# A change to a kernel

A Trainium2 kernel in raw Bass for eight cores. Each change is traced through the code before it is run; then its result is given, and at the end why.

## The inputs

From the reference program:

~~~python
D_MODEL = 1024
BATCH = 8
SEQ = 2048
DEPTH = 4
FOX_HEAD_DIM = 64
FOX_WIDTH = D_MODEL // 2
N_FOX_HEADS = FOX_WIDTH // FOX_HEAD_DIM
CONV_WIDTH = D_MODEL // 2
CONV_KERNEL = 3
N_MEM_HEADS = 4
MEM_HEAD_DIM = 128
MEM_WIDTH = N_MEM_HEADS * MEM_HEAD_DIM
MEM_TOKENS = 256
D_FF = -(-(8 * D_MODEL) // (3 * 256)) * 256
Q_BLOCK = 128
EPS = 1e-6
IN_SPLITS = (FOX_WIDTH, FOX_WIDTH, FOX_WIDTH, N_FOX_HEADS, CONV_WIDTH, CONV_WIDTH, CONV_WIDTH, D_MODEL, D_MODEL)
IN_WIDTH = sum(IN_SPLITS)
kernel_name = "fox_shortconv_gated_hybrid"
def setup_inputs(seed: int = 0) -> dict:
    key = jax.random.key(seed)
    ks = jax.random.split(key, 24)
    L, D = DEPTH, D_MODEL
    def w(k, shape, fan_in):
        return jax.random.normal(k, shape, jnp.float32) * (fan_in ** -0.5)
    def gain(k, shape):
        return 1.0 + 0.05 * jax.random.normal(k, shape, jnp.float32)
    return {
        "x": jax.random.normal(ks[0], (BATCH, SEQ, D), jnp.float32),
        "mem": jax.random.normal(ks[1], (BATCH, MEM_TOKENS, D), jnp.float32),
        "norm_mix": gain(ks[2], (L, D)),
        "w_in": w(ks[3], (L, D, IN_WIDTH), D),
        "b_f": 2.0 + 0.5 * jax.random.normal(ks[4], (L, N_FOX_HEADS), jnp.float32),
        "q_gain": gain(ks[5], (L, FOX_HEAD_DIM)),
        "k_gain": gain(ks[6], (L, FOX_HEAD_DIM)),
        "conv_w": w(ks[7], (L, CONV_KERNEL, CONV_WIDTH), CONV_KERNEL),
        "w_up_a": w(ks[8], (L, FOX_WIDTH, D), FOX_WIDTH),
        "w_up_b": w(ks[9], (L, CONV_WIDTH, D), CONV_WIDTH),
        "w_o": w(ks[10], (L, D, D), 2 * D),
        "norm_mem_q": gain(ks[11], (L, D)),
        "norm_mem_kv": gain(ks[12], (L, D)),
        "w_cq": w(ks[13], (L, D, MEM_WIDTH), D),
        "w_ckv": w(ks[14], (L, D, 2 * MEM_WIDTH), D),
        "cq_gain": gain(ks[15], (L, MEM_HEAD_DIM)),
        "ck_gain": gain(ks[16], (L, MEM_HEAD_DIM)),
        "w_co": w(ks[17], (L, MEM_WIDTH, D), MEM_WIDTH),
        "norm_ffn": gain(ks[18], (L, D)),
        "w_gu": w(ks[19], (L, D, 2 * D_FF), D),
        "w_down": w(ks[20], (L, D_FF, D), D_FF),
    }
~~~

## The kernel

This version passes the check below. Parts that the changes do not touch are left out, as marked.

~~~python
import numpy as np
import ml_dtypes
from contextlib import ExitStack
import concourse.bass as bass
import concourse.mybir as mybir
from concourse.bass_utils import run_bass_kernel_spmd
F32 = mybir.dt.float32
BF16 = mybir.dt.bfloat16
AF = mybir.ActivationFunctionType
ALU = mybir.AluOpType
D = 1024
T = 2048
DEPTH = 4
NB = 8
MEMT = 256
DFF = 2816
NCH = DFF // 128
EPS = 1e-6
ENGS = ("pe", "act", "dve", "pool", "sp")
class Res:
    __slots__ = ("w", "r", "tw", "tr", "live")
    def __init__(self):
        self.w = None
        self.r = {}
        self.tw = 0.0
        self.tr = 0.0
        self.live = None
# ... lines 28 to 37 left out
    def key(self):
        return self.dma_sem if self.dma_sem is not None else self.eng
class Sched:
    def __init__(self):
        self.all = []
        self.dma_keys = []
        self.last_dma = {}
        self.dma_eng = {}
# ... lines 46 to 76 left out
    def emit(self, nc, es, final_waits=()):
# ... lines 78 to 110 left out
        for e in ENGS:
            sems[e] = es.enter_context(nc.semaphore("sem_" + e))
        for k in self.dma_keys:
            sems[k] = es.enter_context(nc.semaphore("dsem_" + k))
# ... lines 115 to 122 left out
        block = es.enter_context(nc.Block())
# ... lines 124 to 140 left out
class Tile:
    __slots__ = ("ap", "lo", "hi", "rs", "name")
    def __init__(self, ap, lo, hi, name):
        self.ap = ap
        self.lo = lo
        self.hi = hi
        self.rs = lo + hi
        self.name = name
class Pool:
    def __init__(self, items):
        self.free = list(items)
    def get(self):
        best = min(self.free, key=lambda t: max(max(r.tw, r.tr) for r in t.rs))
        self.free.remove(best)
        return best
    def put(self, t):
        self.free.append(t)
    def t_avail(self):
        return min(max(max(r.tw, r.tr) for r in t.rs) for t in self.free)
class U:
    __slots__ = ("eng", "ev", "rd", "take", "space")
    def __init__(self, eng, ev=(), rd=(), take=(), space=()):
        self.eng = eng
        self.ev = ev
        self.rd = rd
        self.take = take
        self.space = space
class Thread:
    __slots__ = ("gen", "prio", "u", "name", "group", "slack")
# ... lines 170 to 176 left out
def flat(xs):
    out = []
    for x in xs:
        if isinstance(x, Res):
            out.append(x)
        elif isinstance(x, Tile):
            out.extend(x.rs)
        else:
            out.extend(flat(x))
    return out
def _host_consts():
    cb = np.zeros((128, 12 * 128), np.float32)
    cb[:64, 0:64] = 1.0 / 64
    cb[64:, 64:128] = 1.0 / 64
    cb[:, 128:256] = 1.0 / 128
    cb[:, 256:384] = 1.0 / 1024
    cb[:, 384:512] = 1.0
    for h in range(8):
        base = 64 if h % 2 == 0 else 0
        q0 = 512 + (h // 2) * 128 + base
        k0 = 512 + (4 + h // 2) * 128 + base
        for j, r in enumerate((h, 32 + h, 64 + h)):
            cb[r, q0 + j] = -1.0
            cb[r, k0 + 3 + j] = 1.0
        for j in range(3):
            cb[96, q0 + 3 + j] = 1.0
            cb[96, k0 + j] = 1.0
    return cb.astype(ml_dtypes.bfloat16)
PV_GMIX, PV_GMQ, PV_GMKV, PV_GFFN = 0, 32, 64, 96
PV_QG, PV_KG, PV_CQG, PV_CKG = 128, 132, 136, 140
PV_CONV = 144
PV_BF = 192
PV_N = 196
def _host_pvec(inp):
    pv = np.zeros((128, PV_N), np.float32)
    p = np.arange(128)
    for l in range(DEPTH):
        for k in range(8):
            pv[:, PV_GMIX + l * 8 + k] = inp["norm_mix"][l, k * 128 + p]
            pv[:, PV_GMQ + l * 8 + k] = inp["norm_mem_q"][l, k * 128 + p]
            pv[:, PV_GMKV + l * 8 + k] = inp["norm_mem_kv"][l, k * 128 + p]
            pv[:, PV_GFFN + l * 8 + k] = inp["norm_ffn"][l, k * 128 + p]
        pv[:, PV_QG + l] = inp["q_gain"][l, p % 64]
        pv[:, PV_KG + l] = inp["k_gain"][l, p % 64]
        pv[:, PV_CQG + l] = inp["cq_gain"][l, p]
        pv[:, PV_CKG + l] = inp["ck_gain"][l, p]
        for i in range(3):
            for c in range(4):
                pv[:, PV_CONV + (l * 3 + i) * 4 + c] = inp["conv_w"][l, i, c * 128 + p]
        for base in (0, 32, 64):
            pv[base:base + 8, PV_BF + l] = inp["b_f"][l]
    return pv
P_Q, P_K, P_V, P_Z, P_GB, P_GC, P_GA, P_GBM = 0, 4, 8, 12, 16, 20, 24, 32
P_UP, P_WO, P_CQ, P_CK, P_CV, P_CO = 40, 48, 56, 60, 64, 68
P_G, P_U, P_DN = 72, 94, 116
P_N = 140
PARTS = ((0, 7), (7, 7), (14, 8))
def _host_weights(inp):
    wp = np.zeros((DEPTH, P_N, 128, 8, 128), np.float32)
    wf = np.zeros((DEPTH, 128, 8, 96), np.float32)
    def put(l, p, w, k0=0):
        k = w.shape[0] // 128
        n = w.shape[1] // 128
        wp[l, p:p + n, :, k0:k0 + k, :] = w.reshape(k, 128, n, 128).transpose(2, 1, 0, 3)
    for l in range(DEPTH):
        wi = inp["w_in"][l]
        put(l, P_Q, wi[:, 0:512])
        put(l, P_K, wi[:, 512:1024])
        put(l, P_V, wi[:, 1024:1536])
        put(l, P_Z, wi[:, 1544:2056])
        put(l, P_GB, wi[:, 2056:2568])
        put(l, P_GC, wi[:, 2568:3080])
        put(l, P_GA, wi[:, 3080:4104])
        put(l, P_GBM, wi[:, 4104:5128])
        put(l, P_UP, inp["w_up_a"][l])
        put(l, P_UP, inp["w_up_b"][l], 4)
        put(l, P_WO, inp["w_o"][l])
        put(l, P_CQ, inp["w_cq"][l])
        put(l, P_CK, inp["w_ckv"][l])
        co = inp["w_co"][l].reshape(4, 128, 4, 2, 128)
        wp[l, P_CO:P_CO + 4] = co.transpose(2, 1, 3, 0, 4).reshape(4, 128, 8, 128)
        put(l, P_G, inp["w_gu"][l][:, :DFF])
        put(l, P_U, inp["w_gu"][l][:, DFF:])
        for i, (c0, n) in enumerate(PARTS):
            put(l, P_DN + 8 * i, inp["w_down"][l][c0 * 128:(c0 + n) * 128])
        fw = wi[:, 1536:1544].reshape(8, 128, 8).transpose(1, 0, 2)
        for base in (0, 32, 64):
            wf[l, :, :, base:base + 8] = fw
    return wp.reshape(DEPTH, P_N, 128, 1024), wf.reshape(DEPTH, 128, 768)
B_KV = 0
NKV = 8
KVB = 3584
B_MG = 0
B_CO = 16384
B_QM = 24576
B_Q = 28672
NQ = 3
B_AO = B_Q + NQ * 2048
B_XT = B_AO + 8192
B_KM = B_XT + 4096
B_VM = B_KM + 2048
B_AT = B_VM + 2048
NAT = 16
B_WS = B_AT + NAT * 1024
NWS = 6
B_WF = B_WS + NWS * 2048
NWF = 4
RB_BYTES = B_WF + NWF * 2048
GR = 512
FFN_US = 226.0
MIX_US = (290.0, 345.0)
PACE = 0.85
NS = 2.0
KV_AT = (2, 3, 4, 5)
def build(nl=DEPTH):
    nc = bass.Bass("TRN2", target_bir_lowering=False)
    x_d = nc.dram_tensor("x", [128, 4, 8, 512], F32, kind="ExternalInput").ap()
    mem_d = nc.dram_tensor("mem", [128, 4, 512], F32, kind="ExternalInput").ap()
    cbf_d = nc.dram_tensor("cbf", [128, 12 * 128], BF16, kind="ExternalInput").ap()
    pv_d = nc.dram_tensor("pvec", [128, PV_N], F32, kind="ExternalInput").ap()
    wp_d = nc.dram_tensor("wp", [DEPTH, P_N, 128, 1024], F32, kind="ExternalInput").ap()
    wf_d = nc.dram_tensor("wf", [DEPTH, 128, 768], F32, kind="ExternalInput").ap()
    out_d = nc.dram_tensor("out", [128, 4, 8, 512], F32, kind="ExternalOutput").ap()
    mn_d = nc.dram_tensor("memn", [128, 4, 512], F32).ap()
    kv_d = nc.dram_tensor("kvs", [4, 2, 128, KVB // 2], BF16).ap()
    es = ExitStack()
    with es:
        def sb(name, shape, dt):
            return es.enter_context(nc.sbuf_tensor(name, shape, dt))
        hT = sb("hT", [128, 4, 8, 512], F32)
        uT = sb("uT", [128, 4, 8, 512], BF16)
        RB = sb("RB", [128, RB_BYTES // 2], BF16)
        cbf = sb("cbf_s", [128, 12 * 128], BF16)
        pv = sb("pv_s", [128, PV_N], F32)
        pv2 = sb("pv2_s", [128, 16], F32)
        wfr = sb("wfr", [128, 8, 96], BF16)
        sm_t = sb("small", [128, 16], F32)
        cc_t = sb("ccar", [128, 8], F32)
        sq_t = [sb(f"sq{i}", [128, 512], BF16) for i in range(3)]
        f32_t = [sb(f"f32_{i}", [128, 514], F32) for i in range(6)]
        pt_t = [sb(f"pt{i}", [128, 512], BF16) for i in range(4)]
        ps_t = [es.enter_context(nc.psum_tensor(f"ps{i}", [128, 512], F32)) for i in range(8)]
        S = Sched()
        clk = {e: 0.0 for e in ENGS}
        def one(t, name):
            return Tile(t, [Res()], [Res()], name)
        banks = Pool([Tile(t, [Res()], [], f"ps{i}") for i, t in enumerate(ps_t)])
        sqp = Pool([one(t, f"sq{i}") for i, t in enumerate(sq_t)])
        f32p = Pool([one(t, f"f32_{i}") for i, t in enumerate(f32_t)])
        ptp = Pool([one(t, f"pt{i}") for i, t in enumerate(pt_t)])
        grl = [Res() for _ in range(RB_BYTES // GR)]
        grh = [Res() for _ in range(RB_BYTES // GR)]
        H = [[one(hT[:, tb, k, :], f"h{k}_{tb}") for tb in range(4)] for k in range(8)]
        UT = [[one(uT[:, tb, k, :], f"u{k}_{tb}") for tb in range(4)] for k in range(8)]
        r_const, r_pv2, r_wfr, r_carry, r_mn = Res(), Res(), Res(), Res(), [Res() for _ in range(4)]
        r_cc = [Res() for _ in range(4)]
        r_kvd = [[Res() for _ in range(2)] for _ in range(4)]
        BD64 = cbf[:, 0:128]
        ONES128 = cbf[:, 128:256]
        ONESD = cbf[:, 256:384]
        ONE1 = cbf[:, 384:512]
        EPSC = pv2[:, 12:13]
        def pcol(c):
            return pv[:, c:c + 1]
        fired = set()
        threads = []
        def fire(*name):
            fired.add(name)
        cur = [None]
        spent = {}
        def spawn(gen, prio, name="", group=None, slack=0.06):
            was = cur[0]
            th = Thread(gen, prio, name, group if group is not None else was.group if was else None, slack)
            step(th)
            cur[0] = was
        def step(th):
            cur[0] = th
            try:
                th.u = next(th.gen)
                if th not in threads:
                    threads.append(th)
            except StopIteration:
                if th in threads:
                    threads.remove(th)
        def prio(th):
# ... lines 362 to 367 left out
            return 0.5 if done < PACE * lead else th.prio
        def room(off, n):
            return all(r.live is None for r in grl[off // GR:(off + n) // GR])
        def start_of(u):
# ... lines 372 to 388 left out
        def run():
            while threads:
# ... lines 391 to 406 left out
                step(pick)
        def tile(off, nbytes, name, shape=None, dt=None):
            g = slice(off // GR, (off + nbytes + GR - 1) // GR)
            t = Tile(None, grl[g], grh[g], name)
            for r in t.rs:
                assert r.live is None, (name, r.live)
                r.live = name
            ap = RB[:, off // 2:(off + nbytes) // 2]
            t.ap = ap
            return t
        def drop(t):
            for r in t.rs:
                assert r.live == t.name, (t.name, r.live)
                r.live = None
# ... lines 421 to 435 left out
        LAT = {"pe": 0.25, "act": 0.1, "dve": 0.1, "pool": 0.1, "sp": 0.1}
        def A(eng, meth, reads, writes, n=512, **kw):
            rs, ws = flat(reads), flat(writes)
            t = clk[eng]
            for r in rs:
                t = max(t, r.tw)
            for w in ws:
                t = max(t, w.tw if eng != "pe" else 0.0, w.tr)
            o = S.op(eng, (meth, kw), reads=rs, writes=ws)
            end = t + span_of(eng, meth, n, kw)
            if eng == "pe" and cur[0] is not None and cur[0].group is not None:
                g = cur[0].group
                spent[g] = spent.get(g, 0.0) + span_of(eng, meth, n, kw)
            clk[eng] = end
            for r in rs:
                r.tr = max(r.tr, end)
            for w in ws:
                w.tw = end + LAT[eng]
                w.tr = 0.0
            return o
        def DMA(eng, key, reads, writes, mb=0.5, **kw):
            rs, ws = flat(reads), flat(writes)
            t = clk[eng]
            for r in rs:
                t = max(t, r.tw)
            for w in ws:
                t = max(t, w.tw, w.tr)
            o = S.op(eng, ("dma_start", kw), reads=rs, writes=ws, dma_sem=key)
            clk[eng] = t + 0.9
            clk["dma"] = max(clk.get("dma", 0.0), t) + mb * 5.0
            for r in rs:
                r.tr = max(r.tr, clk["dma"] + 2.0)
            for w in ws:
                w.tw = clk["dma"] + 2.0
                w.tr = 0.0
            return o
        def mm(bank, out, lhsT, rhs, start, stop, reads, n=512):
            A("pe", "matmul", reads, [bank], n=n, out=out, lhsT=lhsT, rhs=rhs, start=start, stop=stop)
        def proj(bank, w, wap, acts, nk):
            for k in range(nk):
                mm(bank, bank.ap[:, :], wap(k), acts[k].ap, k == 0, k == nk - 1, [w, acts[k]])
        def ln_exp(src, reads, dst, scale, bias=None, p=slice(0, 128), n=512):
            kw = {} if bias is None else {"bias": bias}
            rd = reads if bias is None else list(reads) + [r_pv2]
            A("act", "activation", rd, [dst], n=n, out=dst.ap[p, 0:n], in_=src, func=AF.Ln, **({"scale": 1.0} if bias is not None else {}), **kw)
            A("act", "activation", [dst], [dst], n=n, out=dst.ap[p, 0:n], in_=dst.ap[p, 0:n], func=AF.Exp, scale=scale)
        slots = {}
        def load(key, p, off, nb=2048):
            t = tile(off, nb, f"w{key}_{p}")
            DMA("pool", f"w{off}", [], [t], mb=0.4 * nb / 2048, out=t.ap, in_=wp_d[key[0], p][:, 0:nb // 2])
# ... lines 486 to 488 left out
        def W(key, p):
            t = slots[key, p]
            return t, (lambda k: t.ap[:, k, :])
        def unload(key, p):
            drop(slots.pop((key, p)))
        def ring(seq, base, n):
            for i, (key, p, nb) in enumerate(seq):
                off = base + (i % n) * 2048
                yield U("pool", space=[(off, 2048)])
                load(key, p, off, nb)
        def mix_panels(key):
            seq = []
            for pr in range(4):
                seq += [P_K + pr, P_Q + pr, P_V + pr]
            for c in range(4):
                seq += [P_GC + c, P_Z + c, P_GB + c]
            for m in range(8):
                seq += [P_GA + m, P_UP + m, P_GBM + m]
                if key[1] == 0 and m in KV_AT:
                    h = 2 * KV_AT.index(m)
                    seq += [P_CK + h, P_CK + h + 1] if h < 4 else [P_CV + h - 4, P_CV + h - 3]
            seq += [P_WO + m for m in range(8)] + [P_CQ + h for h in range(4)] + [P_CO + i for i in range(4)]
            return [(key, p, 2048) for p in seq]
# ... lines 512 to 519 left out
        def ffn_panels(key):
            seq = []
            for what, part, i in ffn_pieces():
                if what == "gu":
                    seq += [(key, P_G + i, 2048), (key, P_U + i, 2048)]
                else:
                    seq.append((key, P_DN + 8 * part + i, PARTS[part][1] * 256))
            return seq
# ... lines 528 to 549 left out
        def sigmoid(bank, t):
            A("act", "activation", [bank], [t], out=t.ap[:, 0:512], in_=bank.ap[:, :], func=AF.Exp, scale=-1.0)
            A("act", "activation", [t, r_pv2], [t], out=t.ap[:, 0:512], in_=t.ap[:, 0:512], func=AF.Ln, bias=pv2[:, 13:14], scale=1.0)
            A("act", "activation", [t], [t], out=t.ap[:, 0:512], in_=t.ap[:, 0:512], func=AF.Exp, scale=-1.0)
        def resid(bank, m, tb):
            A("dve", "tensor_tensor", [bank, H[m][tb]], [H[m][tb]], out=H[m][tb].ap, in0=bank.ap[:, :], in1=H[m][tb].ap, op=ALU.add)
            banks.put(bank)
        class Blocks:
            def __init__(self):
                self.held = set()
            @property
            def free(self):
                return [b for b in range(NKV) if b not in self.held and room(B_KV + b * KVB, KVB)]
            def when(self, b):
                g = slice((B_KV + b * KVB) // GR, (B_KV + (b + 1) * KVB) // GR)
                return max(max(r.tw, r.tr) for r in grl[g] + grh[g])
            def get(self):
                b = min(self.free, key=self.when)
                self.held.add(b)
                return b
            def t_avail(self):
                return min(self.when(b) for b in self.free)
        kvb = Blocks()
        ct = {}
        kt, qt, vt, ao, co, mg = {}, {}, {}, {}, {}, {}
        nq = [0]
        def f_path(key, tb, first):
            l = key[0]
            u = [UT[k][tb] for k in range(8)]
            if first:
                yield U("pool", space=[(B_XT, 2048)])
                if key[1] == 0:
                    DMA("pool", "wf", [], [r_wfr], mb=0.3, out=wfr[:, :, :], in_=wf_d[l])
                for b in range(2):
                    ct[b] = tile(B_XT + b * 1024, 1024, f"ct{key}_{b}")
                    A("dve", "memset", [], [ct[b].hi], ap=ct[b].ap[64:128, :], constant=1.0)
            yield U("pe", ev=[("u1", l, tb)] + ([] if first else [("ct", l, tb - 1)]), rd=u + [r_wfr], take=[(banks, 1), (f32p, 2)])
            fb, t, cf = banks.get(), f32p.get(), f32p.get()
            for k in range(8):
                mm(fb, fb.ap[0:96, :], wfr[:, k, :], u[k].ap, k == 0, k == 7, [r_wfr, u[k]])
            A("act", "activation", [fb, r_pv2], [t], out=t.ap[0:96, 0:512], in_=fb.ap[0:96, :], func=AF.Exp, bias=pv2[0:96, 8 + l:9 + l], scale=-1.0)
            A("act", "activation", [t, r_pv2], [t], out=t.ap[0:96, 0:512], in_=t.ap[0:96, 0:512], func=AF.Ln, bias=pv2[0:96, 13:14], scale=1.0)
            banks.put(fb)
            init = 0.0 if tb == 0 else sm_t[0:96, tb - 1:tb]
            c = ct[tb % 2]
            A("dve", "tensor_tensor_scan", [t, r_carry], [cf], out=cf.ap[0:96, 0:512], data0=t.ap[0:96, 0:512], data1=t.ap[0:96, 0:512],
              initial=init, op0=ALU.add, op1=ALU.max)
            A("dve", "tensor_copy", [cf], [r_carry], n=1, out=sm_t[0:96, tb:tb + 1], in_=cf.ap[0:96, 511:512])
            for p in (96, 64, 32):
                A("dve", "tensor_copy", [cf], [c], n=260, out=c.ap[0:p, :], in_=cf.ap[0:p, 0:512])
                if p > 32:
                    A("dve", "tensor_tensor", [cf, c], [cf], out=cf.ap[0:p, 0:512], in0=cf.ap[0:p, 0:512], in1=c.ap[0:p, :], op=ALU.subtract)
            f32p.put(t)
            f32p.put(cf)
            fire("ct", l, tb)
        def block(key, pr, tb):
            b = kvb.get()
            off = B_KV + b * KVB
            kt[key, pr, tb] = [tile(off + hh * 1024, 1024, f"k{key}_{pr}_{hh}_{tb}") for hh in range(2)]
            vt[key, pr, tb] = tile(off + 2048, 1536, f"v{key}_{pr}_{tb}")
            kvb.held.discard(b)
            return RB[:, off // 2:(off + KVB) // 2]
        def qkv(key, pr, tb):
            l = key[0]
            wk, wka = W(key, P_K + pr)
            wq, wqa = W(key, P_Q + pr)
            wv, wva = W(key, P_V + pr)
            u = [UT[k][tb] for k in range(8)]
            qs = nq[0] % NQ
            nq[0] += 1
            st = {}
            def part_a(which, w, wa, sq):
                pb = banks.get()
                proj(pb, w, wa, u, 8)
                A("act", "activation", [pb], [sq], out=sq.ap[:, :], in_=pb.ap[:, :], func=AF.Square)
                st[which] = (pb, sq)
            def part_b(which, gcol, tiles):
                pb, sq = st[which]
                msb, rstd = banks.get(), f32p.get()
                mm(msb, msb.ap[:, :], BD64, sq.ap[:, :], True, True, [sq, r_const])
                ln_exp(msb.ap[:, :], [msb], rstd, -0.5, bias=EPSC)
                for hh, t in enumerate(tiles):
                    p = slice(64 * hh, 64 * hh + 64)
                    A("dve", "scalar_tensor_tensor", [pb, rstd, r_const, r_pv2], [t.hi if hh else t.lo],
                      out=t.ap[p, :], in0=pb.ap[p, :], scalar=gcol[p, :], in1=rstd.ap[p, 0:512], op0=ALU.mult, op1=ALU.mult)
                for x in (pb, msb):
                    banks.put(x)
                sqp.put(sq)
                f32p.put(rstd)
            def aug(base, tiles):
                ab = banks.get()
                sel = cbf[:, base + pr * 128: base + (pr + 1) * 128]
                mm(ab, ab.ap[:, :], sel, ct[tb % 2].ap, True, True, [ct[tb % 2], r_const])
                for hh, t in enumerate(tiles):
                    p = slice(0, 64) if hh else slice(64, 128)
                    A("dve", "tensor_copy", [ab], [t.lo if hh else t.hi], out=t.ap[p, :], in_=ab.ap[p, :])
                banks.put(ab)
            yield U("pe", ev=[("u1", l, tb)], rd=u + [wk], take=[(banks, 1), (sqp, 2)])
            sqs = sqp.get(), sqp.get()
            part_a("k", wk, wka, sqs[0])
            yield U("pe", rd=[wq], take=[(banks, 1)])
            part_a("q", wq, wqa, sqs[1])
            yield U("pe", rd=[st["k"][1]], take=[(banks, 1), (f32p, 1), (kvb, 1)])
            whole = block(key, pr, tb)
            part_b("k", pcol(PV_KG + l), kt[key, pr, tb])
            qoff = B_Q + qs * 2048
            yield U("pe", rd=[st["q"][1]], take=[(banks, 1), (f32p, 1)], space=[(qoff, 2048)])
            qt[key, pr, tb] = [tile(qoff + hh * 1024, 1024, f"q{key}_{pr}_{hh}_{tb}") for hh in range(2)]
            part_b("q", pv2[:, l:l + 1], qt[key, pr, tb])
            yield U("pe", rd=[wv], take=[(banks, 1)])
            v = vt[key, pr, tb]
            v3 = v.ap.rearrange("p (i c) -> p i c", c=192)
            vb = banks.get()
            for ii in range(4):
                for k in range(8):
                    mm(vb, vb.ap[:, ii * 128:(ii + 1) * 128], u[k].ap[:, ii * 128:(ii + 1) * 128], wva(k), k == 0, k == 7, [wv, u[k]], n=128)
            vb3 = vb.ap[:, :].rearrange("p (a b) -> p a b", b=128)
            A("pool", "memset", [], [v], n=130, ap=v3[:, :, 64:128], constant=1.0)
            A("dve", "tensor_copy", [vb], [v], n=256, out=v3[:, :, 0:64], in_=vb3[:, :, 0:64])
            A("dve", "tensor_copy", [vb], [v], n=256, out=v3[:, :, 128:192], in_=vb3[:, :, 64:128])
            banks.put(vb)
            yield U("pe", ev=[("ct", l, tb)], rd=[ct[tb % 2]], take=[(banks, 1)])
            aug(512, qt[key, pr, tb])
            yield U("pe", rd=[ct[tb % 2]], take=[(banks, 1)])
            aug(1024, kt[key, pr, tb])
            fire("qkv", key, pr, tb)
            if tb < 2:
                DMA("sp", f"ks{pr}{tb}", kt[key, pr, tb] + [v], [r_kvd[pr][tb]], mb=0.4, out=kv_d[pr, tb], in_=whole)
        def qkv_all(key, after):
            l, hf = key
            for pr in range(4):
                if hf:
                    for tb in range(2):
                        yield U("sp", ev=after, take=[(kvb, 1)])
                        whole = block(key, pr, tb)
                        DMA("sp", f"kr{pr}{tb}", [r_kvd[pr][tb]], kt[key, pr, tb] + [vt[key, pr, tb]], mb=0.4, out=whole, in_=kv_d[pr, tb])
                        fire("qkv", key, pr, tb)
                for tb in (2 * hf, 2 * hf + 1):
                    yield U("pe", ev=after + [("w", key, P_K + pr), ("w", key, P_Q + pr), ("w", key, P_V + pr)])
                    yield from qkv(key, pr, tb)
                for p in (P_K, P_Q, P_V):
                    unload(key, p + pr)
            for b in range(2):
                drop(ct[b])
            fire("qkv", key)
        def att_s(key, queue):
            l, hf = key
            for pr in range(4):
                for j in (2 * hf, 2 * hf + 1):
                    for hh in range(2):
                        for i in range(4 * j + 3):
                            yield U("pe", ev=[("qkv", key, pr, j), ("qkv", key, pr, i // 4)], rd=lambda: [kt[key, pr, i // 4][hh], qt[key, pr, j][hh]], take=[(banks, 1), (ptp, 1)])
                            k_, q_ = kt[key, pr, i // 4][hh], qt[key, pr, j][hh]
                            sbk, pt = banks.get(), ptp.get()
                            cols = []
                            for i2 in ((i, i + 1) if i == 4 * j + 2 else (i,)):
                                c0 = 128 * max(i2 - 4 * j, 0)
                                at = cols[-1][2] + cols[-1][3] if cols else 0
                                cols.append((i2, c0, at, 512 - c0))
                            for i2, c0, at, n in cols:
                                ii = (i2 % 4) * 128
                                mm(sbk, sbk.ap[:, at:at + n], k_.ap[0:128, ii:ii + 128], q_.ap[0:128, c0:512], True, True, [k_, q_], n=n)
                            w = cols[-1][2] + cols[-1][3]
                            A("act", "activation", [sbk], [pt], n=w, out=pt.ap[:, 0:w], in_=sbk.ap[:, 0:w], func=AF.Exp)
                            for i2, c0, at, n in cols:
                                if i2 >= 4 * j:
                                    A("pool", "affine_select", [pt], [pt], n=128, out=pt.ap[:, at:at + 128], in_=pt.ap[:, at:at + 128], pattern=[[1, 128]],
                                      compare_op=ALU.is_ge, fill=0.0, base=0, channel_multiplier=-1)
                            banks.put(sbk)
                            for i2, c0, at, n in cols:
                                queue.append((pr, j, hh, i2, c0, n, pt, at, i2 == cols[-1][0]))
                                fire("s", key, pr, j, hh, i2)
                        drop(qt[key, pr, j][hh])
                for tb in range(2 * hf + 2):
                    for t in kt[key, pr, tb]:
                        drop(t)
        def att_pv(key, queue):
            l, hf = key
            for pr in range(4):
                for j in (2 * hf, 2 * hf + 1):
                    for hh in range(2):
                        ob = None
                        last = 4 * j + 3
                        vlo = 64 * hh
                        for i in range(last + 1):
                            ev = [("s", key, pr, j, hh, i)]
                            yield U("pe", ev=ev, rd=lambda: [queue[0][6]], take=[(banks, 1)] if ob is None else [])
                            _, _, _, _, c0, n, pt, at, done = queue.pop(0)
                            if ob is None:
                                ob = banks.get()
                            v = vt[key, pr, i // 4]
                            va = v.ap.rearrange("p (i c) -> p i c", c=192)[:, i % 4, vlo:vlo + 128]
                            mm(ob, ob.ap[:, c0:512], va, pt.ap[:, at:at + n], i == 0, i == last, [pt, v], n=n)
# ... lines 743 to 747 left out
            fire("att", key)
        def att_fin(key, pr, j, hh, ob):
            olo, dlo = (64, 0) if hh else (0, 64)
            off = B_AO + pr * 2048 + (j % 2) * 1024
# ... lines 752 to 805 left out
        def merge(key):
# ... lines 807 to 837 left out
            for tb in tbs:
                for c in range(4):
                    drop(ao[key, c, tb])
                    drop(co[key, c, tb])
            fire("mrg", key)
        def w_o(key):
            l, hf = key
            yield U("pe", ev=[("mrg", key)])
            kvb.held |= {6, 7}
            tbs = (2 * hf, 2 * hf + 1)
            for m in range(8):
# ... lines 849 to 856 left out
            for tb in tbs:
                for k in range(8):
                    drop(mg[key, k, tb])
                fire("h1", l, tb)
            fire("wo", key)
        kv = {}
        def mem_norm():
            parts = []
            for i in range(4):
                yield U("sp", take=[(f32p, 1)])
                t = f32p.get()
                DMA("sp", f"m{i}", [], [t], mb=0.25, out=t.ap[:, 0:512], in_=mem_d[:, i, :])
                parts.append(t)
            bank = None
            for k in range(8):
                t = parts[k // 2]
                src = t.ap[:, (k % 2) * 256:(k % 2) * 256 + 256]
                yield U("act", rd=[t], take=[(sqp, 1)])
                sq = sqp.get()
                A("act", "activation", [t], [sq], n=256, out=sq.ap[:, 0:256], in_=src, func=AF.Square)
                yield U("pe", rd=[sq], take=[(banks, 1)] if bank is None else [])
                if bank is None:
                    bank = banks.get()
                mm(bank, bank.ap[:, 0:256], ONESD, sq.ap[:, 0:256], k == 0, k == 7, [sq, r_const], n=256)
                sqp.put(sq)
            yield U("act", rd=[bank], take=[(f32p, 1)])
            rstd = f32p.get()
            ln_exp(bank.ap[:, 0:256], [bank], rstd, -0.5, bias=EPSC, n=256)
            banks.put(bank)
            for i in range(4):
                t = parts[i]
                yield U("dve", rd=[rstd])
                for c in range(2):
                    sl = slice(c * 256, c * 256 + 256)
                    A("dve", "tensor_tensor", [t, rstd], [t], n=256, out=t.ap[:, sl], in0=t.ap[:, sl], in1=rstd.ap[:, 0:256], op=ALU.mult)
                yield U("sp", rd=[t])
                DMA("sp", f"n{i}", [t], [r_mn[i]], mb=0.25, out=mn_d[:, i, :], in_=t.ap[:, 0:512])
                f32p.put(t)
            f32p.put(rstd)
            fire("memn")
        def mem_kv(l):
            mt = []
# ... lines 899 to 945 left out
            def __init__(self, n):
                self.free = list(range(n))
            def get(self):
                return self.free.pop(0)
            def put(self, x):
                self.free.append(x)
            def t_avail(self):
                return 0.0
# ... lines 954 to 1000 left out
        def mem_half(key):
            l, hf = key
            tbs = (2 * hf, 2 * hf + 1)
            yield U("pe", ev=[("wo", key), ("u2", l, tbs[0])], space=[(B_AO, 8192), (B_QM, 4096)])
            om = {tb: [tile(B_AO + (tb % 2) * 4096 + h * 1024, 1024, f"om{key}_{tb}_{h}") for h in range(4)] for tb in tbs}
            for h in range(4):
                for tb in tbs:
                    yield U("pe", ev=[("u2", l, tb), ("w", key, P_CQ + h)])
                    spawn(mem_att(key, tb, h, om[tb]), 2.5, "ma")
            for m in range(8):
                for tb in tbs:
                    yield U("pe", ev=[("om", l, tb, h) for h in range(4)] + [("w", key, P_CO + m // 2)], rd=lambda: om[tb] + [slots[key, P_CO + m // 2]], take=[(banks, 1)])
                    w, wa = W(key, P_CO + m // 2)
                    b = banks.get()
                    proj(b, w, lambda k: wa((m % 2) * 4 + k), om[tb], 4)
                    resid(b, m, tb)
                if m % 2:
                    unload(key, P_CO + m // 2)
            for tb in tbs:
                for t in om[tb]:
                    drop(t)
                fire("h2", l, tb)
            if hf:
                for t in kv["k"] + kv["v"]:
                    drop(t)
            kvb.held -= {6, 7}
            fire("mem", key)
        class Places:
            def __init__(self):
                self.held = set()
            @property
            def free(self):
                return [i for i in range(NAT) if i not in self.held]
            def get(self):
                i = min(self.free, key=lambda i: max(grl[(B_AT + i * 1024) // GR].tr, grl[(B_AT + i * 1024) // GR].tw))
                self.held.add(i)
                return i
            def t_avail(self):
                return min(grl[(B_AT + i * 1024) // GR].tr for i in self.free)
# ... lines 1040 to 1094 left out
        def store(tb, m):
            yield U("sp", rd=[H[m][tb]])
            stores[m] = (DMA("sp", f"o{m}", [H[m][tb]], [], mb=0.25, out=out_d[:, tb, m, :], in_=hT[:, tb, m, :]))
        def mixer(key, before):
            l, hf = key
            tbs = (2 * hf, 2 * hf + 1)
            yield U("pe", ev=[("att", before)] if before else [])
            queue = []
            after = [("wo", before)] if before else []
            for tb in tbs:
                spawn(norm_T(l, tb, PV_GMIX + l * 8, [("h3", l - 1, tb)], "u1"), -0.6 + 0.1 * tb, "n1", slack=NS)
            def fp():
                yield U("pe", ev=after + [("qkv", before)] if before else [])
                for i, tb in enumerate(tbs):
                    yield from f_path(key, tb, i == 0)
            spawn(fp(), 2.5, "f")
            spawn(qkv_all(key, after), 3, "qkv")
            spawn(att_s(key, queue), 1, "s")
            spawn(att_pv(key, queue), 0, "pv")
            fire("cgo", key)
            spawn(conv(key), 6, "conv")
            if hf == 0:
                spawn(mem_kv(l), 5, "kv")
            spawn(merge(key), 7, "merge")
            spawn(w_o(key), 4, "wo")
            for tb in tbs:
                spawn(norm_T(l, tb, PV_GMQ + l * 8, [("h1", l, tb)], "u2"), -0.6 + 0.1 * tb, "n2", slack=NS)
                spawn(norm_T(l, tb, PV_GFFN + l * 8, [("h2", l, tb)], "u3"), -0.6 + 0.1 * tb, "n3", slack=NS)
            spawn(mem_half(key), 3, "mem")
            spawn(ffn(key), 8, "ffn", group=("ffn", key))
        DMA("act", "cc", [], [r_const], mb=0.2, out=cbf[:, :], in_=cbf_d[:, :])
        DMA("act", "cp", [], [r_pv2], mb=0.05, out=pv[:, :], in_=pv_d[:, :])
        for k in range(0, 8, 2):
            DMA("sp", f"x0_{k}", [], [H[k][0], H[k + 1][0]], mb=0.25, out=hT[:, 0, k:k + 2, :], in_=x_d[:, 0, k:k + 2, :])
        for tb in range(1, 4):
            DMA("sp", f"x{tb}", [], [H[k][tb] for k in range(8)], mb=1.0, out=hT[:, tb, :, :], in_=x_d[:, tb, :, :])
        for tb in range(4):
            fire("h3", -1, tb)
        A("dve", "tensor_scalar", [r_pv2], [r_pv2], n=4, out=pv2[:, 0:4], in0=pv[:, PV_QG:PV_QG + 4], scalar1=0.125, scalar2=None, op0=ALU.mult)
        A("dve", "tensor_scalar", [r_pv2], [r_pv2], n=4, out=pv2[:, 4:8], in0=pv[:, PV_CQG:PV_CQG + 4], scalar1=float(128 ** -0.5), scalar2=None, op0=ALU.mult)
        A("dve", "tensor_scalar", [r_pv2], [r_pv2], n=4, out=pv2[:, 8:12], in0=pv[:, PV_BF:PV_BF + 4], scalar1=-1.0, scalar2=None, op0=ALU.mult)
        A("dve", "memset", [], [r_pv2], n=1, ap=pv2[:, 12:13], constant=EPS)
        A("dve", "memset", [r_const], [r_pv2, r_const], n=1, ap=pv2[:, 13:14], constant=1.0)
        keys = [(l, hf) for l in range(nl) for hf in range(2)]
        spawn(ring([x for key in keys for x in mix_panels(key)], B_WS, NWS), -1, "ring")
        spawn(ring([x for key in keys for x in ffn_panels(key)], B_WF, NWF), -1, "fring")
        spawn(mem_norm(), 5, "mn")
        for i, key in enumerate(keys):
            spawn(mixer(key, keys[i - 1] if i else None), -2, "mixer", group=("mix", key))
        run()
        build.clock = dict(clk)
        S.emit(nc, es, final_waits=[stores[m] for m in range(8)])
    return nc
def make_in_maps(inputs):
    cbf = _host_consts()
    pvec = _host_pvec(inputs)
    wp, wf = _host_weights(inputs)
    x = np.asarray(inputs["x"], dtype=np.float32)
    mem = np.asarray(inputs["mem"], dtype=np.float32)
    maps = []
    for b in range(x.shape[0]):
        xt = x[b].reshape(4, 512, 8, 128).transpose(3, 0, 2, 1)
        mt = mem[b].reshape(MEMT, 8, 128).transpose(2, 1, 0).reshape(128, 4, 512)
        maps.append({"x": np.ascontiguousarray(xt), "mem": np.ascontiguousarray(mt), "cbf": cbf, "pvec": pvec, "wp": wp, "wf": wf})
    return maps
def kernel(**inputs):
    inputs = {k: np.asarray(v) for k, v in inputs.items()}
    nc = build()
    maps = make_in_maps(inputs)
    res = run_bass_kernel_spmd(nc, maps, core_ids=list(range(NB)))
    out = [np.asarray(r["out"], dtype=np.float32).transpose(1, 3, 2, 0).reshape(T, D) for r in res.results]
    return np.stack(out, axis=0)
~~~

## The check

Each version is built for the chip and then run in the instruction-level simulator with its race detector on. The run must end, and the outputs must be finite and agree with the reference within bounds. A version can fail by a data race, a semaphore race, a deadlock, NaN or inf, wrong values, a read of memory that it has not written, or a refusal by the build. The simulator fills memory that was never written with NaN and refuses most reads of bytes that still belong to an earlier tile.

## Change 1, to the kernel above

~~~diff
--- before.py
+++ after.py
@@ -185,22 +185,12 @@
             out.extend(flat(x))
     return out
 def _host_consts():
-    cb = np.zeros((128, 12 * 128), np.float32)
+    cb = np.zeros((128, 4 * 128), np.float32)
     cb[:64, 0:64] = 1.0 / 64
     cb[64:, 64:128] = 1.0 / 64
     cb[:, 128:256] = 1.0 / 128
     cb[:, 256:384] = 1.0 / 1024
     cb[:, 384:512] = 1.0
-    for h in range(8):
-        base = 64 if h % 2 == 0 else 0
-        q0 = 512 + (h // 2) * 128 + base
-        k0 = 512 + (4 + h // 2) * 128 + base
-        for j, r in enumerate((h, 32 + h, 64 + h)):
-            cb[r, q0 + j] = -1.0
-            cb[r, k0 + 3 + j] = 1.0
-        for j in range(3):
-            cb[96, q0 + 3 + j] = 1.0
-            cb[96, k0 + j] = 1.0
     return cb.astype(ml_dtypes.bfloat16)
 PV_GMIX, PV_GMQ, PV_GMKV, PV_GFFN = 0, 32, 64, 96
 PV_QG, PV_KG, PV_CQG, PV_CKG = 128, 132, 136, 140
@@ -292,13 +282,15 @@
     nc = bass.Bass("TRN2", target_bir_lowering=False)
     x_d = nc.dram_tensor("x", [128, 4, 8, 512], F32, kind="ExternalInput").ap()
     mem_d = nc.dram_tensor("mem", [128, 4, 512], F32, kind="ExternalInput").ap()
-    cbf_d = nc.dram_tensor("cbf", [128, 12 * 128], BF16, kind="ExternalInput").ap()
+    cbf_d = nc.dram_tensor("cbf", [128, 4 * 128], BF16, kind="ExternalInput").ap()
     pv_d = nc.dram_tensor("pvec", [128, PV_N], F32, kind="ExternalInput").ap()
     wp_d = nc.dram_tensor("wp", [DEPTH, P_N, 128, 1024], F32, kind="ExternalInput").ap()
     wf_d = nc.dram_tensor("wf", [DEPTH, 128, 768], F32, kind="ExternalInput").ap()
     out_d = nc.dram_tensor("out", [128, 4, 8, 512], F32, kind="ExternalOutput").ap()
     mn_d = nc.dram_tensor("memn", [128, 4, 512], F32).ap()
     kv_d = nc.dram_tensor("kvs", [4, 2, 128, KVB // 2], BF16).ap()
+    one_d = nc.dram_tensor("ones", [8, 8, 3, 512], BF16, kind="ExternalInput").ap()
+    ag_d = nc.dram_tensor("aug", [4, 2, 8, 6, 512], BF16).ap()
     es = ExitStack()
     with es:
         def sb(name, shape, dt):
@@ -306,7 +298,7 @@
         hT = sb("hT", [128, 4, 8, 512], F32)
         uT = sb("uT", [128, 4, 8, 512], BF16)
         RB = sb("RB", [128, RB_BYTES // 2], BF16)
-        cbf = sb("cbf_s", [128, 12 * 128], BF16)
+        cbf = sb("cbf_s", [128, 4 * 128], BF16)
         pv = sb("pv_s", [128, PV_N], F32)
         pv2 = sb("pv2_s", [128, 16], F32)
         wfr = sb("wfr", [128, 8, 96], BF16)
@@ -329,6 +321,7 @@
         H = [[one(hT[:, tb, k, :], f"h{k}_{tb}") for tb in range(4)] for k in range(8)]
         UT = [[one(uT[:, tb, k, :], f"u{k}_{tb}") for tb in range(4)] for k in range(8)]
         r_const, r_pv2, r_wfr, r_carry, r_mn = Res(), Res(), Res(), Res(), [Res() for _ in range(4)]
+        r_ag = [[Res() for _ in range(2)] for _ in range(4)]
         r_cc = [Res() for _ in range(4)]
         r_kvd = [[Res() for _ in range(2)] for _ in range(4)]
         BD64 = cbf[:, 0:128]
@@ -577,12 +570,11 @@
             l = key[0]
             u = [UT[k][tb] for k in range(8)]
             if first:
-                yield U("pool", space=[(B_XT, 2048)])
+                yield U("pool", space=[(B_XT, 4096)])
                 if key[1] == 0:
                     DMA("pool", "wf", [], [r_wfr], mb=0.3, out=wfr[:, :, :], in_=wf_d[l])
                 for b in range(2):
-                    ct[b] = tile(B_XT + b * 1024, 1024, f"ct{key}_{b}")
-                    A("dve", "memset", [], [ct[b].hi], ap=ct[b].ap[64:128, :], constant=1.0)
+                    ct[b] = tile(B_XT + b * 2048, 2048, f"ct{key}_{b}")
             yield U("pe", ev=[("u1", l, tb)] + ([] if first else [("ct", l, tb - 1)]), rd=u + [r_wfr], take=[(banks, 1), (f32p, 2)])
             fb, t, cf = banks.get(), f32p.get(), f32p.get()
             for k in range(8):
@@ -596,11 +588,16 @@
               initial=init, op0=ALU.add, op1=ALU.max)
             A("dve", "tensor_copy", [cf], [r_carry], n=1, out=sm_t[0:96, tb:tb + 1], in_=cf.ap[0:96, 511:512])
             for p in (96, 64, 32):
-                A("dve", "tensor_copy", [cf], [c], n=260, out=c.ap[0:p, :], in_=cf.ap[0:p, 0:512])
+                A("dve", "tensor_copy", [cf], [c], n=260, out=c.ap[0:p, 0:512], in_=cf.ap[0:p, 0:512])
                 if p > 32:
-                    A("dve", "tensor_tensor", [cf, c], [cf], out=cf.ap[0:p, 0:512], in0=cf.ap[0:p, 0:512], in1=c.ap[0:p, :], op=ALU.subtract)
+                    A("dve", "tensor_tensor", [cf, c], [cf], out=cf.ap[0:p, 0:512], in0=cf.ap[0:p, 0:512], in1=c.ap[0:p, 0:512], op=ALU.subtract)
             f32p.put(t)
             f32p.put(cf)
+            A("dve", "tensor_scalar", [c], [c], n=130, out=c.ap[0:96, 512:1024], in0=c.ap[0:96, 0:512], scalar1=-1.0, scalar2=None, op0=ALU.mult)
+            for j in range(3):
+                for kq, lo in ((0, 0), (1, 512)):
+                    DMA("sp", f"aw{kq}{tb}", [c], [r_ag[tb][kq]], mb=0.02, out=ag_d[tb, kq, :, 3 * (1 - kq) + j, :], in_=c.ap[32 * j:32 * j + 8, lo:lo + 512])
+            drop(c)
             fire("ct", l, tb)
         def block(key, pr, tb):
             b = kvb.get()
@@ -608,7 +605,10 @@
             kt[key, pr, tb] = [tile(off + hh * 1024, 1024, f"k{key}_{pr}_{hh}_{tb}") for hh in range(2)]
             vt[key, pr, tb] = tile(off + 2048, 1536, f"v{key}_{pr}_{tb}")
             kvb.held.discard(b)
-            return RB[:, off // 2:(off + KVB) // 2]
+            return off
+        def kv_parts(off, pr, tb):
+            return ((RB[0:70, off // 2:off // 2 + 1024], kv_d[pr, tb][0:70, 0:1024]),
+                    (RB[:, off // 2 + 1024:(off + KVB) // 2], kv_d[pr, tb][:, 1024:KVB // 2]))
         def qkv(key, pr, tb):
             l = key[0]
             wk, wka = W(key, P_K + pr)
@@ -630,31 +630,28 @@
                 ln_exp(msb.ap[:, :], [msb], rstd, -0.5, bias=EPSC)
                 for hh, t in enumerate(tiles):
                     p = slice(64 * hh, 64 * hh + 64)
-                    A("dve", "scalar_tensor_tensor", [pb, rstd, r_const, r_pv2], [t.hi if hh else t.lo],
-                      out=t.ap[p, :], in0=pb.ap[p, :], scalar=gcol[p, :], in1=rstd.ap[p, 0:512], op0=ALU.mult, op1=ALU.mult)
+                    A("dve", "scalar_tensor_tensor", [pb, rstd, r_const, r_pv2], [t.lo],
+                      out=t.ap[0:64, :], in0=pb.ap[p, :], scalar=gcol[p, :], in1=rstd.ap[p, 0:512], op0=ALU.mult, op1=ALU.mult)
                 for x in (pb, msb):
                     banks.put(x)
                 sqp.put(sq)
                 f32p.put(rstd)
-            def aug(base, tiles):
-                ab = banks.get()
-                sel = cbf[:, base + pr * 128: base + (pr + 1) * 128]
-                mm(ab, ab.ap[:, :], sel, ct[tb % 2].ap, True, True, [ct[tb % 2], r_const])
-                for hh, t in enumerate(tiles):
-                    p = slice(0, 64) if hh else slice(64, 128)
-                    A("dve", "tensor_copy", [ab], [t.lo if hh else t.hi], out=t.ap[p, :], in_=ab.ap[p, :])
-                banks.put(ab)
+            def aug(kq, k, tiles, off):
+                to = RB[64:70, off // 2:off // 2 + 1024].rearrange("p (h n) -> p h n", n=512)
+                DMA("sp", k, [r_ag[tb][kq]], [t.hi for t in tiles], mb=0.03, out=to, in_=ag_d[tb, kq, 2 * pr:2 * pr + 2].rearrange("h r n -> r h n"))
             yield U("pe", ev=[("u1", l, tb)], rd=u + [wk], take=[(banks, 1), (sqp, 2)])
             sqs = sqp.get(), sqp.get()
             part_a("k", wk, wka, sqs[0])
             yield U("pe", rd=[wq], take=[(banks, 1)])
             part_a("q", wq, wqa, sqs[1])
-            yield U("pe", rd=[st["k"][1]], take=[(banks, 1), (f32p, 1), (kvb, 1)])
-            whole = block(key, pr, tb)
+            yield U("pe", ev=[("ct", l, tb)], rd=[st["k"][1]], take=[(banks, 1), (f32p, 1), (kvb, 1)])
+            off = block(key, pr, tb)
+            aug(0, f"ak{off}", kt[key, pr, tb], off)
             part_b("k", pcol(PV_KG + l), kt[key, pr, tb])
             qoff = B_Q + qs * 2048
             yield U("pe", rd=[st["q"][1]], take=[(banks, 1), (f32p, 1)], space=[(qoff, 2048)])
             qt[key, pr, tb] = [tile(qoff + hh * 1024, 1024, f"q{key}_{pr}_{hh}_{tb}") for hh in range(2)]
+            aug(1, f"aq{qs}", qt[key, pr, tb], qoff)
             part_b("q", pv2[:, l:l + 1], qt[key, pr, tb])
             yield U("pe", rd=[wv], take=[(banks, 1)])
             v = vt[key, pr, tb]
@@ -668,29 +665,25 @@
             A("dve", "tensor_copy", [vb], [v], n=256, out=v3[:, :, 0:64], in_=vb3[:, :, 0:64])
             A("dve", "tensor_copy", [vb], [v], n=256, out=v3[:, :, 128:192], in_=vb3[:, :, 64:128])
             banks.put(vb)
-            yield U("pe", ev=[("ct", l, tb)], rd=[ct[tb % 2]], take=[(banks, 1)])
-            aug(512, qt[key, pr, tb])
-            yield U("pe", rd=[ct[tb % 2]], take=[(banks, 1)])
-            aug(1024, kt[key, pr, tb])
             fire("qkv", key, pr, tb)
             if tb < 2:
-                DMA("sp", f"ks{pr}{tb}", kt[key, pr, tb] + [v], [r_kvd[pr][tb]], mb=0.4, out=kv_d[pr, tb], in_=whole)
+                for here, there in kv_parts(off, pr, tb):
+                    DMA("sp", f"ks{pr}{tb}", kt[key, pr, tb] + [v], [r_kvd[pr][tb]], mb=0.2, out=there, in_=here)
         def qkv_all(key, after):
             l, hf = key
             for pr in range(4):
                 if hf:
                     for tb in range(2):
                         yield U("sp", ev=after, take=[(kvb, 1)])
-                        whole = block(key, pr, tb)
-                        DMA("sp", f"kr{pr}{tb}", [r_kvd[pr][tb]], kt[key, pr, tb] + [vt[key, pr, tb]], mb=0.4, out=whole, in_=kv_d[pr, tb])
+                        off = block(key, pr, tb)
+                        for here, there in kv_parts(off, pr, tb):
+                            DMA("sp", f"kr{pr}{tb}", [r_kvd[pr][tb]], kt[key, pr, tb] + [vt[key, pr, tb]], mb=0.2, out=here, in_=there)
                         fire("qkv", key, pr, tb)
                 for tb in (2 * hf, 2 * hf + 1):
                     yield U("pe", ev=after + [("w", key, P_K + pr), ("w", key, P_Q + pr), ("w", key, P_V + pr)])
                     yield from qkv(key, pr, tb)
                 for p in (P_K, P_Q, P_V):
                     unload(key, p + pr)
-            for b in range(2):
-                drop(ct[b])
             fire("qkv", key)
         def att_s(key, queue):
             l, hf = key
@@ -708,7 +701,7 @@
                                 cols.append((i2, c0, at, 512 - c0))
                             for i2, c0, at, n in cols:
                                 ii = (i2 % 4) * 128
-                                mm(sbk, sbk.ap[:, at:at + n], k_.ap[0:128, ii:ii + 128], q_.ap[0:128, c0:512], True, True, [k_, q_], n=n)
+                                mm(sbk, sbk.ap[:, at:at + n], k_.ap[0:70, ii:ii + 128], q_.ap[0:70, c0:512], True, True, [k_, q_], n=n)
                             w = cols[-1][2] + cols[-1][3]
                             A("act", "activation", [sbk], [pt], n=w, out=pt.ap[:, 0:w], in_=sbk.ap[:, 0:w], func=AF.Exp)
                             for i2, c0, at, n in cols:
@@ -863,7 +856,7 @@
         def mem_norm():
             parts = []
             for i in range(4):
-                yield U("sp", take=[(f32p, 1)])
+                yield U("sp", ev=[("mem0",), ("qkv", (0, 0), 2, 1)], take=[(f32p, 1)])
                 t = f32p.get()
                 DMA("sp", f"m{i}", [], [t], mb=0.25, out=t.ap[:, 0:512], in_=mem_d[:, i, :])
                 parts.append(t)
@@ -1123,13 +1116,21 @@
             spawn(mem_half(key), 3, "mem")
             spawn(ffn(key), 8, "ffn", group=("ffn", key))
         DMA("act", "cc", [], [r_const], mb=0.2, out=cbf[:, :], in_=cbf_d[:, :])
+        for tb in range(4):
+            for kq in range(2):
+                DMA("sp", "ao", [], [x for y in r_ag for x in y], mb=0.01, out=ag_d[tb, kq][:, 3 * kq:3 * kq + 3, :], in_=one_d[2 * tb + kq])
         DMA("act", "cp", [], [r_pv2], mb=0.05, out=pv[:, :], in_=pv_d[:, :])
         for k in range(0, 8, 2):
             DMA("sp", f"x0_{k}", [], [H[k][0], H[k + 1][0]], mb=0.25, out=hT[:, 0, k:k + 2, :], in_=x_d[:, 0, k:k + 2, :])
-        for tb in range(1, 4):
-            DMA("sp", f"x{tb}", [], [H[k][tb] for k in range(8)], mb=1.0, out=hT[:, tb, :, :], in_=x_d[:, tb, :, :])
-        for tb in range(4):
-            fire("h3", -1, tb)
+        fire("h3", -1, 0)
+        def x_load():
+            for tb in range(1, 4):
+                yield U("sp", ev=[("u1", 0, tb - 1) if tb < 3 else ("qkv", (0, 0), 1, 1)])
+                last = UT[7][tb - 1] if tb < 3 else vt[(0, 0), 1, 1]
+                DMA("sp", f"x{tb}", [last], [H[k][tb] for k in range(8)], mb=1.0, out=hT[:, tb, :, :], in_=x_d[:, tb, :, :])
+                fire("h3", -1, tb)
+                if tb == 1:
+                    fire("mem0")
         A("dve", "tensor_scalar", [r_pv2], [r_pv2], n=4, out=pv2[:, 0:4], in0=pv[:, PV_QG:PV_QG + 4], scalar1=0.125, scalar2=None, op0=ALU.mult)
         A("dve", "tensor_scalar", [r_pv2], [r_pv2], n=4, out=pv2[:, 4:8], in0=pv[:, PV_CQG:PV_CQG + 4], scalar1=float(128 ** -0.5), scalar2=None, op0=ALU.mult)
         A("dve", "tensor_scalar", [r_pv2], [r_pv2], n=4, out=pv2[:, 8:12], in0=pv[:, PV_BF:PV_BF + 4], scalar1=-1.0, scalar2=None, op0=ALU.mult)
@@ -1138,6 +1139,7 @@
         keys = [(l, hf) for l in range(nl) for hf in range(2)]
         spawn(ring([x for key in keys for x in mix_panels(key)], B_WS, NWS), -1, "ring")
         spawn(ring([x for key in keys for x in ffn_panels(key)], B_WF, NWF), -1, "fring")
+        spawn(x_load(), -1, "x")
         spawn(mem_norm(), 5, "mn")
         for i, key in enumerate(keys):
             spawn(mixer(key, keys[i - 1] if i else None), -2, "mixer", group=("mix", key))
@@ -1148,6 +1150,7 @@
 def make_in_maps(inputs):
     cbf = _host_consts()
     pvec = _host_pvec(inputs)
+    ones = np.ones((8, 8, 3, 512), ml_dtypes.bfloat16)
     wp, wf = _host_weights(inputs)
     x = np.asarray(inputs["x"], dtype=np.float32)
     mem = np.asarray(inputs["mem"], dtype=np.float32)
@@ -1155,7 +1158,7 @@
     for b in range(x.shape[0]):
         xt = x[b].reshape(4, 512, 8, 128).transpose(3, 0, 2, 1)
         mt = mem[b].reshape(MEMT, 8, 128).transpose(2, 1, 0).reshape(128, 4, 512)
-        maps.append({"x": np.ascontiguousarray(xt), "mem": np.ascontiguousarray(mt), "cbf": cbf, "pvec": pvec, "wp": wp, "wf": wf})
+        maps.append({"x": np.ascontiguousarray(xt), "mem": np.ascontiguousarray(mt), "cbf": cbf, "ones": ones, "pvec": pvec, "wp": wp, "wf": wf})
     return maps
 def kernel(**inputs):
     inputs = {k: np.asarray(v) for k, v in inputs.items()}
~~~

### Trace

1. Hunks in order.
 - `_host_consts`: `cb` shrinks from 12*128 to 4*128 columns, and the selection columns go.
 - `cbf_d` and `cbf_s` shrink alike. New DRAM `one_d` [8,8,3,512] (input) and `ag_d` [4,2,8,6,512], both bf16.
 - `r_ag`: 4 by 2 new `Res`.
 - `f_path`: `ct` tiles grow to 2048 bytes at `B_XT`; the memset of ones goes; a negated copy, six `aw` DMAs and `drop(c)` are added.
 - `block` returns `off`; `kv_parts` splits a block into rows 0:70 of K and all rows of V.
 - `qkv`: both heads write rows 0:64; `aug` becomes a DMA into rows 64:70; the `ct` wait moves earlier.
 - `ks`/`kr`: two DMAs per key. The drop of `ct` in `qkv_all` goes.
 - `att_s`: contraction over 70 rows.
 - `mem_norm` waits on `("mem0",)` and `("qkv",(0,0),2,1)`.
 - Preamble: eight `ao` DMAs; x blocks 1 to 3 move into thread `x_load`. `make_in_maps` adds `ones`.

2. Does any printed line still read `cbf` past column 512? `BD64`, `ONES128`, `ONESD`, `ONE1` end at 512. The only other reader, `sel = cbf[:, base + pr * 128...]`, is removed. Closed on the printed lines.

3. Do the six augmented rows keep their meaning? Before, q rows 0..2 were -c and rows 3..5 ones; k rows 0..2 ones and rows 3..5 +c. Now for kq=0 (K), `ag_d[tb, 0, :, 3+j, :]` receives `c.ap[32j:32j+8, 0:512]`, so +c; `ao` fills `3*kq:3*kq+3` = 0:3 with ones. For kq=1 (Q), rows j receive columns 512:1024, which `scalar1=-1.0` made -c; `ao` fills 3:6. The rows match term by term, and negating bf16 is exact. Head h sits at row h of each 32-row group through `wf`, and `2*pr:2*pr+2` takes heads 2pr and 2pr+1, the same as the old `h // 2`.

4. Shapes. `aw`: [8,512] to [8,512]. `ao`: [8,3,512] both sides. `aug`: target `RB[64:70, 1024 cols]` as [6,2,512]; source [2,6,512] rearranged to [6,2,512]. The target's partition is dim 0 and later dims stay within the row, as the Trainium skill's DMA page demands. All are bf16 to bf16 on `sp`, so no cast is asked of HWDGE.

5. Is every byte of `ag_d` and of the K/Q rows written before its first read? `ao` writes the ones rows for all four tb and both kq, with all `r_ag` as writes. `aw` writes the rest. `aug` reads `r_ag[tb][kq]` and is emitted after `ev=[("ct", l, tb)]`, which fires after the `aw` emission, so its dependency is the layer's own `aw`, not an old one. For Q the same unit came earlier in the same generator. Rows 0:64 come from `part_b`, rows 64:70 from `aug`; `k_.ap[0:70, ...]` and `q_.ap[0:70, ...]` read exactly those. Rows 70:128 are never read: `kv_parts` spills 0:70 only. The V memset and two copies fill 4*192 = 768 columns = 1536 bytes.

6. Are lo/hi resources right? lo guards rows 0:64, hi rows 64:128. `part_b` now writes `[t.lo]` for both heads into `t.ap[0:64, :]`; `aug` writes hi. The attention reads the whole tile. Consistent.

7. Is the head-1 write legal? `in0=pb.ap[64:128]` (PSUM), `in1=rstd.ap[64:128]`, `scalar=gcol[64:128]`, output rows 0:64. The two SBUF operands share a start quadrant. The Trainium skill's Vector page tracks the output quadrant separately from inputs, so a shifted output at most holds the instruction. One PSUM tensor input only. It closes.

8. Several DMAs share one key: could a wait for the last pass on another's increments? The DMA page warns that two in flight on one semaphore can fill each other's count, and that one queue does not order completions. `aw{kq}{tb}` j=0,1,2 all write `r_ag[tb][kq]`; the eight `ao` all write every `r_ag`; both `ks` write `r_kvd[pr][tb]`; both `kr` write the same tiles. So each is a write-after-write on its predecessor, and `key()` returns the DMA semaphore rather than the engine. Values: `ao` counts 16, 32, ..., 128. How `Sched` turns this into waits is in omitted lines.

9. Reuse of `ak{off}` and `aq{qs}`: the next `aug` on a slot writes hi resources that matmuls read, and those matmuls waited on the previous `aug`; so the earlier DMA landed first. Next-layer `aw` writes `r_ag`, whose readers are recorded per key; a later reader on the same key follows the earlier one by that chain. DRAM reuse is covered.

10. `ct` lifetime. `B_XT` to `B_KM` is 4096 bytes, so two 2048-byte tiles fit. For key (l,hf), tb%2 uses ct[0] then ct[1], each once, dropped once. After `drop(c)` another tile may claim the region, but the granule resources keep the `aw` reads, so a new writer waits. `mem_kv`'s claims are left out. The `tensor_scalar` on `c` reads 0:96 by 0:512, fully written by the p=96 copy, and is ordered by reads `[c]`.

11. Can the earlier `ct` wait close a cycle? At that unit `qkv` holds two banks and two of three `sqp`. `f_path` for that tb needs one bank, two `f32p`, `u1` (already fired, since `qkv` waited on it) and the previous `ct`; it takes no `sqp`. First trip (0,0), tb=0: only `first` space is needed, and `mem_kv` lacks `memn` then. Middle (l,1), tb=2: `f_path` and `qkv` both wait on `("wo", (l,0))`. No printed loop.

12. `x_load`: tb=1 waits `("u1",0,0)`, fed by `fire("h3",-1,0)`; tb=2 waits `("u1",0,1)`, fed by tb=1; tb=3 waits `("qkv",(0,0),1,1)`, which needs blocks 0 and 1 only. `vt[(0,0),1,1]` exists by then. `mem_norm` waits on qkv of pair 2, whose panels precede the CK/CV panels in the ring. It now holds up to four `f32p` of six, plus `rstd`, beside conv and attention; whether those hold buffers across yields is left out. A shortage is thinkable but no printed line shows one.

13. Semaphores: new names are 8 `aw`, 8 `ak`, 3 `aq`, 1 `ao`, 20 in all. The printed old ones are near 60, against the 256 on the core, of which some are reserved. SBUF shrinks by 2 KiB per partition.

14. Weighing: no fault follows from a printed line. The riskiest access is `aug` reading `ag_d` after three same-key writes, closed by its dependency on the last `aw` and by `ev=[("ct", l, tb)]`. What remains is the static schedule's buffer pressure around the delayed `mem_norm`. The forecast is a pass.

Verdict before the run: it passes the check (chance of passing: 77 in 100).

### Result

The version passed the check.

## Why change 1 passed

A near version failed with a semaphore race:

~~~text
SemaphoreRace: SP (I-48389) waits for semaphore $106 dsem_ao >= 16, which can be met by SP (I-48374) (incremented it to 16) and also by SP (I-48381) (incremented it to 128): on hardware the wait may pass after either.
~~~

From that version to this one:

~~~diff
--- before.py
+++ after.py
@@ -1119,5 +1119,5 @@
         for tb in range(4):
             for kq in range(2):
-                DMA("sp", "ao", [], [r_ag[tb][kq]], mb=0.01, out=ag_d[tb, kq][:, 3 * kq:3 * kq + 3, :], in_=one_d[2 * tb + kq])
+                DMA("sp", "ao", [], [x for y in r_ag for x in y], mb=0.01, out=ag_d[tb, kq][:, 3 * kq:3 * kq + 3, :], in_=one_d[2 * tb + kq])
         DMA("act", "cp", [], [r_pv2], mb=0.05, out=pv[:, :], in_=pv_d[:, :])
         for k in range(0, 8, 2):
~~~

The easiest place to break is the key `ao`: eight DMAs on `sp` raise one semaphore, `dsem_ao`, by 16 each, to 128 in all.

In the near version each wrote only its own `[r_ag[tb][kq]]`. The eight resources differ, so no dependency ran between the DMAs and all could be in flight together. The first `aw` on `r_ag[0][0]` then had to wait for the first `ao` alone, likely the `dsem_ao >= 16` of the message. That count can be met by the increment that made 16 or by another DMA's; the message names I-48374 and I-48381. The DMA page of the Trainium skill states the same danger: completions are not in issue order, and two DMAs in flight on one semaphore can fill each other's count.

In this version each `ao` lists `[x for y in r_ag for x in y]` as writes. Every `ao` is thus, in the declared writes, a write-after-write on the one before. Any later user of an `r_ag` entry depends on the last `ao`, whose value, 128, only the complete series reaches. The rule that decides the case comes from the message, and the skill page supports it.

On a chip. No chip run of this version is shown, and a pass in the simulator leaves that open.

The trace in hindsight. Step 8 decided it: it asked the right question and pointed at the shared writes of `ao`, with 16 to 128 counted correctly.

Step 8 leaned on the omitted lines of `Sched` for how dependencies become waits. Steps 10 to 12 left `mem_kv`, conv and the buffers of the delayed `mem_norm` open. The pass settles, for the simulator, that these waits suffice and that no deadlock arises. Step 14 named the `aug` reads after the `aw` writes as riskiest; the near version's fault lay in the `ao` writes before them, which step 8 had covered.

To carry over. When several DMAs share one semaphore, check for each wait that every increment it does not count is ordered after the wait or after the increments it counts; a wait for the total, here 128, leaves no increment uncounted.
